# A change to a kernel

A Trainium2 kernel in Tile. Each change is traced through the code before it is run; then its result is given, and at the end why.

## The inputs

From the reference program:

~~~python
D_MODEL = 1024
BATCH = 1
SEQ = 1024
DEPTH = 1
GRID_W = 64
CTX_LEN = 256
D_SSD = D_MODEL
SSD_HEADDIM = 64
SSD_HEADS = D_SSD // SSD_HEADDIM
SSD_GROUPS = 4
SSD_HEADS_PER_GROUP = SSD_HEADS // SSD_GROUPS
SSD_STATE = 128
CONV_W = 5
CHUNK = 128
CONV_DIM = D_SSD + 2 * SSD_GROUPS * SSD_STATE
D_FOURIER = D_MODEL // 2
FOURIER_GROUPS = 4
FOURIER_CH = D_FOURIER // FOURIER_GROUPS
D_MIX = D_SSD + D_FOURIER
D_PROJ = D_SSD + CONV_DIM + 2 * SSD_HEADS + D_FOURIER
N_EXPERT_GROUPS = 4
EXPERTS_PER_GROUP = 8
N_EXPERTS = N_EXPERT_GROUPS * EXPERTS_PER_GROUP
TOP_K_INNER = 2
D_EXPERT = D_MODEL // 2
EXPERT_BLOCK = 128
EPS = 1e-6
kernel_name = 'hybrid_ssd_fourier_hmoe_dit_block'
_drawn_inputs = setup_inputs
def setup_inputs(seed: int = 0) -> dict:
    key = jax.random.key(seed)
    ks = jax.random.split(key, 26)
    f32 = jnp.float32
    def nrm(k, shape, scale):
        return jax.random.normal(k, shape, f32) * scale
    def gain(k, shape):
        return 1.0 + 0.05 * jax.random.normal(k, shape, f32)
    dt0 = jnp.exp(jax.random.uniform(ks[10], (DEPTH, 2, SSD_HEADS), f32,
                                     math.log(1e-3), math.log(1e-1)))
    dt_bias = dt0 + jnp.log(-jnp.expm1(-dt0))
    a_log = jnp.log(jax.random.uniform(ks[11], (DEPTH, 2, SSD_HEADS), f32, 1.0, 16.0))
    return {
        'x': nrm(ks[0], (BATCH, SEQ, D_MODEL), 1.0),
        'c': nrm(ks[1], (BATCH, D_MODEL), 1.0),
        'ctx': nrm(ks[2], (BATCH, CTX_LEN, D_MODEL), 1.0),
        'c_ctx': nrm(ks[3], (D_MODEL,), 1.0),
        'w_mod': nrm(ks[4], (DEPTH, D_MODEL, 6 * D_MODEL), D_MODEL ** -0.5),
        'b_mod': nrm(ks[5], (DEPTH, 6 * D_MODEL), 0.02),
        'norm1': gain(ks[6], (DEPTH, D_MODEL)),
        'w_in': nrm(ks[7], (DEPTH, D_MODEL, D_PROJ), D_MODEL ** -0.5),
        'conv_w': nrm(ks[8], (DEPTH, CONV_W, CONV_DIM), CONV_W ** -0.5),
        'conv_b': nrm(ks[9], (DEPTH, CONV_DIM), 0.02),
        'dt_bias': dt_bias,
        'a_log': a_log,
        'd_skip': gain(ks[12], (DEPTH, SSD_HEADS)),
        'ssd_norm': gain(ks[13], (DEPTH, D_SSD)),
        'w_four': nrm(ks[14], (DEPTH, FOURIER_GROUPS, FOURIER_CH, FOURIER_CH), FOURIER_CH ** -0.5),
        'w_out': nrm(ks[15], (DEPTH, D_MIX, D_MODEL), D_MIX ** -0.5),
        'norm2': gain(ks[16], (DEPTH, D_MODEL)),
        'w_rg': nrm(ks[17], (DEPTH, D_MODEL, N_EXPERT_GROUPS), D_MODEL ** -0.5),
        'b_rg': nrm(ks[18], (DEPTH, N_EXPERT_GROUPS), 0.01),
        'w_re': nrm(ks[19], (DEPTH, N_EXPERT_GROUPS, D_MODEL, EXPERTS_PER_GROUP), D_MODEL ** -0.5),
        'b_re': nrm(ks[20], (DEPTH, N_EXPERT_GROUPS, EXPERTS_PER_GROUP), 0.01),
        'w_eg': nrm(ks[21], (DEPTH, N_EXPERTS, D_MODEL, D_EXPERT), D_MODEL ** -0.5),
        'w_eu': nrm(ks[22], (DEPTH, N_EXPERTS, D_MODEL, D_EXPERT), D_MODEL ** -0.5),
        'w_ed': nrm(ks[23], (DEPTH, N_EXPERTS, D_EXPERT, D_MODEL), D_EXPERT ** -0.5),
        'final_norm': gain(ks[24], (D_MODEL,)),
    }
def setup_inputs(seed=0):
    import zlib
    import numpy as np
    out = dict(_drawn_inputs(seed))
    spreads = {}
    factors = {'d_skip': 5.047, 'b_rg': 3.161, 'b_re': 3.959}
    for name, (base, spread) in spreads.items():
        noise = np.random.default_rng([zlib.crc32(name.encode()), seed]).standard_normal(out[name].shape)
        drawn = base * np.exp(spread * noise) if base else spread * noise
        out[name] = jnp.asarray(drawn.astype(out[name].dtype))
    for name, factor in factors.items():
        out[name] = (out[name] * factor).astype(out[name].dtype)
    return out
~~~

## The kernel

This version passes the check below. Parts that the changes do not touch are left out, as marked.

~~~python
import itertools
from contextlib import ExitStack
import concourse.bass as bass
import concourse.tile as tile
from concourse import mybir
from concourse._compat import with_exitstack
F32 = mybir.dt.float32
F32R = mybir.dt.float32r
I32 = mybir.dt.int32
AF = mybir.ActivationFunctionType
ALU = mybir.AluOpType
AX = mybir.AxisListType
PSUM = bass.MemoryType.PSUM
DRAM = bass.MemoryType.DRAM
P = 128
D = 1024
KT = D // P
L = 1024
LC = 256
NQ = (L + LC) // P
NLAT = L // P
EPS = 1e-6
COL_XS, COL_B, COL_C, COL_DT, COL_F = 1024, 2048, 2560, 3072, 3104
# ... lines 24 to 32 stand in the diff
NRAW = 12
NPRE = (10, 12)
AHEAD = 2
NSPL = 4
XBUFS = {"xe": 5, "ae": 5}
TINY = 1.0e-37
@with_exitstack
def block_kernel(ctx: ExitStack, tc: tile.TileContext, A):
    nc = tc.nc
    V, S, G, T = nc.vector, nc.scalar, nc.gpsimd, nc.tensor
    const = ctx.enter_context(tc.tile_pool(name="const", bufs=1))
    ps = ctx.enter_context(tc.tile_pool(name="ps", bufs=8, space=PSUM))
    dram = ctx.enter_context(tc.tile_pool(name="dram", bufs=1, space=DRAM))
# ... lines 46 to 48 left out
    def row_ap(ap, n, parts=P):
        return bass.AP(tensor=ap.tensor, offset=ap.offset, ap=[[0, parts], [1, n]])
    phase1 = ctx.enter_context(ExitStack())
    wctx = ctx.enter_context(ExitStack())
    stream = wctx.enter_context(tc.tile_pool(name="stream", bufs=2, side="right"))
    begin = ctx.enter_context(ExitStack())
    rows = begin.enter_context(tc.tile_pool(name="rows", bufs=1, side="right"))
    ident0 = rows.tile([P, P], F32, name="ident0")
    nc.scalar.dma_start(ident0, A["k_ident"])
# ... lines 58 to 62 left out
    rows_c = rows.tile([16, P], F32, name="rows_c")
    for i, nm in enumerate(("c", "c_ctx")):
        nc.scalar.dma_start(rows_c[8 * i:8 * i + 8, :],
                            bass.AP(tensor=A[nm].tensor, offset=A[nm].offset, ap=[[P, 8], [1, P]]))
    rows_a = rows.tile([P, P], F32, name="rows_a")
    r = 0
    for nm, n in (("norm1", 8), ("ssd_norm", 8), ("conv_b", 16), ("conv_w", 80), ("b_mod", 16)):
        src = A[nm]
        flat = bass.AP(tensor=src.tensor, offset=src.offset, ap=[[P, n], [1, P]])
        nc.gpsimd.dma_start(rows_a[r:r + n, :], flat)
        r += n
    cols = const.tile([P, 144], F32, name="cols")
    pb = bank()
    T.transpose(pb[:, 0:16], rows_c, ident[:16, :16])
    V.tensor_copy(cols[:, 0:16], pb[:, 0:16])
    sil = const.tile([P, 8, 2], F32, name="sil")
    sil4 = rows.tile([P, 8, 4], F32R, name="sil4")
    th = const.tile([P, 16], F32, name="sil_t")
    S.activation(th, cols[:, 0:16], AF.Tanh, scale=0.5)
    V.scalar_tensor_tensor(th, th, 1.0, cols[:, 0:16], op0=ALU.add, op1=ALU.mult)
# ... lines 83 to 85 left out
    n1_cols = cols[:, 16:24]
    sn_cols = cols[:, 24:32]
    cb_cols = cols[:, 32:48]
    cw_cols = cols[:, 48:128]
    bm_cols = cols[:, 128:144]
# ... lines 91 to 93 left out
    neg_half = const.tile([P, 10], F32, name="neg_half")
    V.memset(neg_half, -0.5)
    ones = const.tile([P, P], F32, name="ones")
    V.memset(ones, 1.0)
    def rsqrt_mean(out, ssq, n, eps, pool):
        t = pool.tile([P, out.shape[1]], F32, name="rs_t", bufs=2)
        V.tensor_scalar(t, ssq, 1.0 / n, eps, op0=ALU.mult, op1=ALU.add)
        G.tensor_tensor(out, t, neg_half[:, : out.shape[1]], op=ALU.pow)
    nc.gpsimd.dma_start(sel4, A["k_sel4"])
    nc.gpsimd.dma_start(tri, A["k_tri"])
    dsk = const.tile([P, 8], F32, name="dsk")
    dsk_all = rows.tile([P, 16], F32, name="dsk_all")
    nc.gpsimd.dma_start(dsk_all, row_ap(A["d_skip"], 16))
    for j in range(2):
        G.tensor_copy(dsk[64 * j:64 * j + 64, :], dsk_all[64 * j:64 * j + 64, j::2])
    x_in = A["x"][0]
    ctx_in = A["ctx"][0]
    w_mod = A["w_mod"][0]
    w_in = A["w_in"][0]
# ... lines 113 to 115 left out
    h_hi = main.tile([P, KT, L], F32R, name="h_hi")
    h_lo = main.tile([P, KT, L], F32R, name="h_lo")
    four_d = dram.tile([4, P, L], F32, name="four_d")
    mod_d = dram.tile([4, D], F32, name="mod_d")
    H0_d = dram.tile([P, 4, 2, 256], F32, name="H0_d")
    order = [(c, P) for g in range(4) for c in (COL_XS + g * 256, COL_XS + g * 256 + P, COL_B + g * P)]
    order.append((COL_DT, 32))
# ... lines 123 to 132 left out
    yb = dram.tile([2 * L, D], F32, name="yb")
    def load_w():
        if nload[0] == len(order):
            return
        col, n = order[nload[0]]
        nload[0] += 1
        i = nload[0] - 20
        if 0 <= i < 2 * NLAT:
            nc.sync.dma_start(yb[i * P:(i + 1) * P], A["k_zero"].to_broadcast([P, D]))
        tag = "wm2" if nload[0] % 2 == 0 and nload[0] < 16 else "w_raw"
        raw = stream.tile([P, KT, P], F32, name="w_raw", tag=tag, bufs=1)
        nc.sync.dma_start(raw[:, :, :n], w_in[:, col:col + n].rearrange("(k p) n -> p k n", p=P))
        hi = stream.tile([P, KT, P], F32R, name="w_hi")
        lo = stream.tile([P, KT, P], F32R, name="w_lo")
        S.activation(hi[:, :, :n], raw[:, :, :n], AF.Copy)
        G.tensor_tensor(lo[:, :, :n], raw[:, :, :n], hi[:, :, :n].bitcast(F32), op=ALU.subtract)
        ready.append((col, hi, lo))
    def next_w(col):
        if not ready:
            load_w()
        c, hi, lo = ready.pop(0)
        assert c == col
        load_w()
        return hi, lo
    def proj(out, w, n, hhi, hlo, t0, t1, step=KT):
        hi, lo = w
        for k in range(KT):
            T.matmul(out, hi[:, k, :n], hhi[:, k, t0:t1], start=(k == 0), stop=False)
            T.matmul(out, hi[:, k, :n], hlo[:, k, t0:t1], start=False, stop=False)
            T.matmul(out, lo[:, k, :n], hhi[:, k, t0:t1], start=False, stop=(k == KT - 1))
# ... lines 163 to 179 left out
    def padded(pool, n, **kw):
        u = pool.tile([P, n + 4], F32, **kw)
        G.memset(u[:, 0:2], 0.0)
        G.memset(u[:, n + 2:n + 4], 0.0)
        return u
    def weave(*parts):
        parts = [[iter(g), w, 0.0] for g, w in parts]
        while parts:
            p = min(parts, key=lambda p: p[2] / p[1])
            try:
                p[2] += next(p[0])
            except StopIteration:
                parts.remove(p)
# ... lines 193 to 198 left out
    def mod_slices(slices):
        if slices[0] == 0:
            rows_b = wk.tile([P, P], F32, name="rows_b", tag="macc")
            for r, src, n in ((0, A["b_mod"][:, 2 * D:], 32), (32, A["norm2"], 8)):
                nc.sync.dma_start(rows_b[r:r + n, :],
                                  bass.AP(tensor=src.tensor, offset=src.offset, ap=[[P, n], [1, P]]))
# ... lines 205 to 209 left out
        def finish(s, acc):
            pt = bank((P, 4))
            for i in range(4):
                T.matmul(pt[:, i:i + 1], acc[:, i * P:(i + 1) * P], ones[:, 0:1], start=True, stop=True)
            cs = slice(4 * s, 4 * s + 4)
            V.tensor_add(mcols[:, cs], pt, bcols[:, cs])
            if s in (4, 5):
                V.scalar_tensor_tensor(mcols[:, cs], mcols[:, cs], 1.0, bcols[:, 4 * s + 16:4 * s + 20],
                                       op0=ALU.add, op1=ALU.mult)
        prev = None
        for s in slices:
            acc = wk.tile([P, MW], F32, name="macc")
            for k in range(0, KT, 2):
                wm = stream.tile([P, 2, MW], F32, name="wm2", tag="wm2", bufs=1)
                nc.sync.dma_start(wm, w_mod[k * P:(k + 2) * P, 2 * D + s * MW:2 * D + (s + 1) * MW]
# ... lines 225 to 231 left out
                if k == 4 and prev:
                    finish(*prev)
# ... lines 234 to 236 left out
        finish(*prev)
# ... lines 238 to 245 left out
    ecs = main.tile([P, 2, NLAT, 16], F32, name="ecs")
    cfx = main.tile([P, 2, NQ, 16], F32, name="cfx")
    nbias = main.tile([P, 2, NLAT, 16], F32, name="nbias")
    csr = main.tile([P, L], F32R, name="csr")
# ... lines 250 to 259 left out
    hc_hi = ctxp.tile([P, KT, LC], F32R, name="hc_hi")
    hc_lo = ctxp.tile([P, KT, LC], F32R, name="hc_lo")
# ... lines 262 to 266 left out
    def load_x(q, src, **kw):
        xt[q] = early.tile([P, D], F32, name=f"xt{q}", **kw)
        nc.sync.dma_start(xt[q], src)
    def norm_in(q0, q1):
        for q in range(q0, q1):
            scr = early.tile([P, D], mybir.dt.bfloat16, name="scr")
            S.activation(scr, xt[q], AF.Square, accum_out=ssq[:, q:q + 1])
        rsqrt_mean(rstd[:, q0:q1], ssq[:, q0:q1], D, EPS, early)
# ... lines 275 to 283 left out
        S.activation(dhi, pt, AF.Identity, bias=bmod[:, j, k:k + 1], scale=amod[:, j, k:k + 1])
# ... lines 285 to 352 left out
    def latent_h():
        for hf in range(2):
# ... lines 355 to 358 left out
            for k in range(KT):
                if hf == 0 and k == 4:
                    norm_in(6, NQ)
                ts = slice(hf * 512, (hf + 1) * 512)
# ... lines 363 to 391 left out
    def dt_path(dp):
# ... lines 393 to 403 left out
        W = NQ * 32
# ... lines 405 to 413 left out
        S.activation(ex, ex, AF.Exp, scale=-1.0)
# ... lines 415 to 427 left out
        V.scalar_tensor_tensor(acc, acc, 2.0, sr, op0=ALU.add, op1=ALU.mult)
# ... lines 429 to 434 left out
        cs, tot = bank((P, W)), bank((P, W))
# ... lines 436 to 466 left out
    def context_states(cw):
        prev = None
        def finish(g, pss):
            h0 = cw.tile([P, 2, 256], F32, name="h0c")
            for d in range(2):
                V.tensor_mul(hv(h0[:, d, :]), hv(pss[0][:, d * 256:(d + 1) * 256]),
                             hb(dec[:, d, 1 if d == 0 else 0, 4 * g:4 * g + 4]))
                V.tensor_add(h0[:, d, :], h0[:, d, :], pss[1][:, d * 256:(d + 1) * 256])
            nc.sync.dma_start(H0_d[:, g], h0)
# ... lines 476 to 492 left out
    def proj_group(g, st):
        st["xs"] = [ga.tile([P, L], F32, name=f"xsT{m}", bufs=2) for m in range(2)]
        st["C"] = ga.tile([P, L], F32, name="CT", bufs=2)
        todo = []
        for col, key in zip(group_cols(g), ("x0", "x1", "B", "C")):
# ... lines 498 to 600 left out
    def ssd_group(g, st):
# ... lines 602 to 676 left out
        def gate(j, m):
# ... lines 678 to 680 left out
            ts = slice(j * 512, (j + 1) * 512)
            yt = wk.tile([P, 512], F32, name="yt")
            V.scalar_tensor_tensor(yt, st["xs"][m][:, ts], dsk[:, 2 * g + m:2 * g + m + 1], pt, op0=ALU.mult,
                                   op1=ALU.add)
# ... lines 685 to 687 left out
        last = NLAT - 1
# ... lines 689 to 735 left out
    ga = ga_ctx.enter_context(tc.tile_pool(name="ga", bufs=1, side="right"))
# ... lines 737 to 756 left out
    late = ctx.enter_context(tc.tile_pool(name="late", bufs=1))
    g2row = late.tile([P, D], F32, name="g2row")
    NTAB = NE + NFIX + NX
    gate_t = late.tile([P, NTAB], F32, name="gate_t")
    tabs = late.tile([P, 2 * NE], F32, name="tabs")
    idx_t = late.tile([P, NTAB], I32, name="idx_t")
    idx_x = late.tile([P, NTAB], I32, name="idx_x")
# ... lines 764 to 777 left out
    raw_pool = moe_ctx.enter_context(tc.tile_pool(name="raw", bufs=1))
    places_free = list(range(NRAW))
    def new_raw(shape, dt=F32):
        n = places_free.pop(0)
        return n, raw_pool.tile(shape, dt, name="e_raw", tag=f"e_raw{n}")
# ... lines 783 to 786 left out
    xb = dram.tile([L, D], F32, name="xb")
    hb2 = dram.tile([L, D], F32, name="hb2")
# ... lines 789 to 796 left out
    def split_wo(j):
        w, raw = wo[j], wo_raw[j]
# ... lines 799 to 831 left out
    mh, reds, rss, x1s, x1Ts, sq2s, parts, acc = {}, {}, {}, {}, {}, {}, {}, {}
# ... lines 833 to 843 left out
        G.tensor_tensor(mlo, mx, mhi.bitcast(F32), op=ALU.subtract)
# ... lines 845 to 885 left out
    xgp = moe_ctx.enter_context(tc.tile_pool(name="xgp", bufs=1, side="right"))
    xgs = [xgp.tile([P, D], F32, name=f"xg{i}") for i in range(2)]
    op = phase2.enter_context(tc.tile_pool(name="op", bufs=1, side="right"))
    ow = phase2.enter_context(tc.tile_pool(name="ow", bufs=2, side="right"))
    wr = op.tile([P, KT, 36], F32, name="wr")
    nc.sync.dma_start(wr[:, :, 0:4], A["w_rg"][0].rearrange("(k p) g -> p k g", p=P))
    for g in range(4):
        nc.sync.dma_start(wr[:, :, 4 + 8 * g:12 + 8 * g], A["w_re"][0, g].rearrange("(k p) e -> p k e", p=P))
    br = op.tile([P, 36], F32, name="br")
    nc.sync.dma_start(br[:, 0:4], row_ap(A["b_rg"], 4))
    nc.sync.dma_start(br[:, 4:36], row_ap(A["b_re"], 32))
    def prep_four(c):
        split_mix(four_d, c, 4, ow)
        x1s[c] = ow.tile([P, D], F32, name="x1", bufs=3)
# ... lines 900 to 907 left out
    for j, nm in ((0, "g1row"), (2, "a2row"), (1, "s2row")):
        row[j] = op.tile([P, D], F32, name=nm)
        with tc.issue_after(last_load.ins):
            nc.sync.dma_start(row[j], mod_d[j:j + 1, :].to_broadcast([P, D]))
    g1row, s2row, a2row = row[0], row[1], row[2]
    mcol = mcols[:, 8:24]
    wra = op.tile([P, KT, 36], F32, name="wra")
    def router_weights():
        V.tensor_tensor(wra, wr, mcol[:, 8:16, None].to_broadcast([P, KT, 36]), op=ALU.mult)
        pt = bank((P, 36))
        for k in range(KT):
            T.matmul(pt, mcol[:, k:k + 1].to_broadcast([P, P]), wr[:, k, :], start=(k == 0), stop=(k == KT - 1))
# ... lines 920 to 923 left out
    for t in xgs:
        G.memset(t, 0.0)
    def mix_in(c, cs, t):
        V.tensor_mul(t, t, g1row[:, cs])
        V.tensor_add(x1s[c][:, cs], x1s[c][:, cs], t)
    MT = 0.65
    def product(units):
        for c, n, part in units:
            if (c, 8) in mh:
                parts[c] = mh.pop((c, 8)) + mh.pop((c, 4))
                sq2s[c] = ow.tile([P, 2], F32, name="sq2", bufs=3)
            ks = range(8, 12) if part else range(0, 8)
            pt = acc[n, part] = bank()
            if (c, n, part) == (NLAT - 1, 1, 1):
                t = ow.tile([P, 512], F32, name="mixt")
                V.tensor_scalar_mul(t, acc[n, 0], rss[c])
                mix_in(c, slice(n * 512, (n + 1) * 512), t)
            for k in ks:
                w = wo[6 * n + k // 2]
                T.matmul(pt, parts[c][k][0], w[:, 0, k % 2], start=(k == ks[0]), stop=False)
                T.matmul(pt, parts[c][k][0], w[:, 1, k % 2], start=False, stop=False)
                T.matmul(pt, parts[c][k][1], w[:, 0, k % 2], start=False, stop=(k == ks[-1]))
                yield MT
            if part:
                cs = slice(n * 512, (n + 1) * 512)
                t = ow.tile([P, 512], F32, name="mixt")
                if (c, n, part) == (NLAT - 1, 1, 1):
                    for i in range(2):
                        ci = slice(n * 512 + i * 256, n * 512 + (i + 1) * 256)
# ... lines 953 to 955 left out
                else:
                    S.activation(t, acc[n, 0], AF.Copy, scale=rss[c])
                    V.tensor_add(t, t, pt)
                    mix_in(c, cs, t)
                S.activation(t, x1s[c][:, cs], AF.Square, accum_out=sq2s[c][:, n:n + 1])
    def second_norm(c):
        ts = slice(c * P, (c + 1) * P)
        x1, sq2 = x1s[c], sq2s[c]
        nc.sync.dma_start(xb[ts, :], x1)
        V.tensor_add(sq2[:, 0:1], sq2[:, 0:1], sq2[:, 1:2])
        rsqrt_mean(sq2[:, 1:2], sq2[:, 0:1], D, EPS, ow)
    def second_mod(c):
        ts = slice(c * P, (c + 1) * P)
        x1, sq2 = x1s[c], sq2s[c]
        h2 = ow.tile([P, D], F32, name="h2", bufs=1)
        V.scalar_tensor_tensor(h2, x1, sq2[:, 1:2], a2row, op0=ALU.mult, op1=ALU.mult)
        h2p = ow.tile([P, D], F32, name="h2p", bufs=1)
        (V if c < NLAT - 1 else G).tensor_tensor(h2p.rearrange("t (k p) -> t p k", p=P),
                                                 h2.rearrange("t (p k) -> t p k", p=P),
                                                 s2row.rearrange("t (p k) -> t p k", p=P), op=ALU.add)
        nc.sync.dma_start(hb2[ts, :], h2p)
    def turn(c, halves=(0, 1)):
        if 0 in halves:
            x1Ts[c] = ow.tile([P, KT, P], F32, name="x1T")
# ... lines 980 to 986 left out
    def router(c, halves=(0, 1)):
# ... lines 988 to 990 left out
        for j in halves:
            for k in range(4 * j, 4 * j + 4):
                T.matmul(pt, x1Ts[c][:, k, :], wra[:, k, :], start=(k == 0), stop=(k == KT - 1))
# ... lines 994 to 1007 left out
        V.tensor_reduce(m, vals, axis=AX.X, op=ALU.max)
        t = rt(n, name + "_t")
        V.tensor_tensor(t, vals, bc(m, n), op=ALU.is_lt)
        V.scalar_tensor_tensor(t, t, 64.0, io(n), op0=ALU.mult, op1=ALU.add)
        ix = rt(1, name + "_i")
        V.tensor_reduce(ix, t, axis=AX.X, op=ALU.min)
        return m, ix
    def token_rows(cs):
        V.tensor_scalar(idx_x[:, cs], idx_t[:, cs], 4 * L - 1 - L, None, op0=ALU.bitwise_and)
    def route(r):
        c0 = 2 * r
        lg = lgs.pop(r)
# ... lines 1020 to 1025 left out
        V.tensor_reduce(pg, eg, axis=AX.X, op=ALU.add)
        V.reciprocal(pg, pg)
        og = rt(4, "og")
        V.tensor_tensor(og, io(4), bc(ig, 4), op=ALU.is_equal)
# ... lines 1030 to 1038 left out
        V.tensor_tensor(o1, io(8), bc(i1, 8), op=ALU.is_equal)
# ... lines 1040 to 1044 left out
        V.tensor_tensor(o2, io(8), bc(i2, 8), op=ALU.is_equal)
        zs = rt(1, "zs")
        V.tensor_reduce(zs, es, axis=AX.X, op=ALU.add)
        V.reciprocal(zs, zs)
        V.tensor_tensor(es, es, bc(zs, 8), op=ALU.mult)
        pj = rt(2, "pj")
        st8 = rt(8, "st8")
        for j, o in enumerate((o1, o2)):
# ... lines 1053 to 1055 left out
        V.tensor_reduce(ps2, pj, axis=AX.X, op=ALU.add)
        V.reciprocal(ps2, ps2)
        V.tensor_tensor(ps2, ps2, pg, op=ALU.mult)
        V.tensor_tensor(gates[:, c0:c0 + 2, :], pj, bc(ps2, 2), op=ALU.mult)
        eid = rt(2, "eid")
        for j, ix in enumerate((i1, i2)):
# ... lines 1062 to 1068 left out
    def places(r):
        c0 = 2 * r
        ohr = oh[:, c0:c0 + 2]
        bothf = boths.pop(r).rearrange("p c e -> p (c e)")
# ... lines 1073 to 1092 left out
    def tables_of(r):
        ohs, rv = slotp.pop(r)
# ... lines 1095 to 1103 left out
    w_g, w_u, w_d = A["w_eg"][0], A["w_eu"][0], A["w_ed"][0]
    def load_part(e, i):
        w = (w_g, w_u, w_d)[i // 2]
        w = w[e] if isinstance(e, int) else w[bass.ds(e, 1)].rearrange("o k n -> (o k) n")
        place, raw = new_raw([P, 4, 512])
        if i < 4:
            load = nc.sync.dma_start(raw, w.rearrange("(p k) n -> p k n", p=P)[:, i % 2 * 4:i % 2 * 4 + 4, :])
        else:
            load = nc.sync.dma_start(raw.rearrange("p (k j) n -> p k (j n)", j=2),
                                     w[i % 2 * 2 * P:(i % 2 + 1) * 2 * P, :].rearrange("(k p) n -> p k n", p=P))
        loads.append(load.ins)
        if len(loads) > AHEAD:
            tc.add_manual_dep(load.ins, loads[-1 - AHEAD].name,
                              mybir.DependencyInfo(mybir.DependencyClass.Sync, mybir.DependencyReason.DATA),
                              reason="loads in flight")
        return place, raw
    steps = [[NE - K0 + e] for e in range(K0)]
    groups = [list(range(K0))]
    few = iter(range(LAST[-1] + 1, NE - K0))
    for r, m in zip(BIG, FEW):
        groups.append(list(range(len(steps), len(steps) + 1 + m)))
        steps += [[r, NE + r] if r < NFIX else [r]] + [[next(few)] for _ in range(m)]
    groups.append(list(range(len(steps), len(steps) + len(LAST))))
    steps += [[r] for r in LAST]
    assert len(steps) == NE
    def units_of(group):
# ... lines 1130 to 1135 stand in the diff
    weights, regs = {}, {}
    def load_ahead(upto=NE, n=None):
        for j in range(len(weights), n or len(seq)):
            st, i = seq[j]
            if st >= upto or not places_free:
                break
            if st >= K0 and st not in regs:
                col = steps[st][0]
                regs[st] = nc.values_load(perm[0:1, col:col + 1], engines=[mybir.EngineType.SP], min_val=0,
# ... lines 1145 to 1150 stand in the diff
    N1 = NLAT - 2
    first_c = [(0, n, part) for part in range(2) for n in range(2)]
    mid_c = [[(c, n, part) for n in range(2) for part in range(2)] for c in range(1, N1)]
    last_c = [(c, n, part) for n in range(2) for c in (N1, N1 + 1) for part in range(2)]
    def end_tile(c):
        second_norm(c)
        if c < NLAT - 1:
            second_mod(c)
        if c + 2 < NLAT:
            prep_ssd(c + 2)
            prep_four(c + 2)
    tasks = []
    def at(t, f, *args):
        tasks.append((t, f, args))
    at(6.5 * MT, prep_rs, 0)
    at(15.5 * MT, router_weights)
    for c in range(N1):
        t = c * CW
        at(t + 20.5 * MT, prep_rs, c + 1)
        t += CW
        at(t + MT, end_tile, c)
        at(t + 8.0, turn, c)
        at(t + 10.5, router, c)
        if c % 2:
            at(t + 10.6, route, c // 2)
            at(t + CW + 8.0, places, c // 2)
            at(t + CW + 13.0, tables_of, c // 2)
    t = N1 * CW
    at(t + 2.0, prep_rs, N1 + 1)
    at(t + 1.5 * CW + MT, end_tile, N1)
    for c, h, dt in ((N1, 0, 0.5), (N1 + 1, 0, 1.0), (N1, 1, 1.5)):
        at(t + dt * CW + 5.0, turn, c, [h])
        at(t + dt * CW + 7.0, router, c, [h])
# ... lines 1184 to 1186 left out
    for dt in itertools.chain(*(product(u) for u in (first_c, *mid_c, last_c))):
        now += dt
        while tasks and tasks[0][0] <= now + 0.01:
            _, f, args = tasks.pop(0)
            f(*args)
    second_norm(NLAT - 1)
    for _, f, args in tasks:
        f(*args)
    nc.sync.dma_start(g2row, mod_d[3:4, :].to_broadcast([P, D]))
    load_ahead(K0, NPRE[0])
    turn(NLAT - 1, [1])
    router(NLAT - 1, [1])
    route(3)
    second_mod(NLAT - 1)
# ... lines 1201 to 1203 left out
    V.tensor_scalar(idx_t[:, NE - K0:NE], tabs[:, 0:K0], sid[:, 1, 0:1], None, op0=ALU.add)
    token_rows(slice(NE - K0, NE))
    V.tensor_copy(gate_t[:, NE - K0:NE], tabs[:, NE:NE + K0])
    phase2.close()
    mp = moe_ctx.enter_context(tc.tile_pool(name="moe", bufs=2))
    def tmp(shape, name, dt=F32):
        return mp.tile(shape, dt, name=name, bufs=1)
    def sums(row, name):
        t = tmp([P, 2, NE], name)
        V.tensor_copy(t[:, 0], row)
        for i, d in enumerate((1, 2, 4, 8, 16)):
            a, b = t[:, i % 2], t[:, (i + 1) % 2]
            V.tensor_copy(b[:, 0:d], a[:, 0:d])
            V.tensor_add(b[:, d:], a[:, d:], a[:, 0:NE - d])
        return t[:, 1]
    def rows_of(col):
# ... lines 1220 to 1233 stand in the diff
        V.scalar_tensor_tensor(key, base[0:NE, NLAT, :], float(NE), iot[0:NE], op0=ALU.mult, op1=ALU.subtract)
        V.tensor_scalar(key[:, 0:K0], iot[0:NE, 0:K0], -1.0, -float(NE), op0=ALU.mult, op1=ALU.add)
        kc, rc = tmp([NE, 1], "rk_kc"), tmp([NE, 1], "rk_rc")
        V.tensor_mul(t, key, eye)
        V.tensor_reduce(kc, t, axis=AX.X, op=ALU.add)
        V.tensor_scalar(t, key, kc, None, op0=ALU.is_gt)
        V.tensor_reduce(rc, t, axis=AX.X, op=ALU.add)
        pm = tmp([NE, NE], "rk_p")
        V.tensor_scalar(pm, iot[0:NE], rc, None, op0=ALU.is_equal)
        pc = tmp([NE, 1], "rk_pc")
        V.tensor_scalar_add(pc, sid[0:NE, 1, 0:1], -2.0 * L)
        pt = bank((NE, 2 * P))
        for i in range(2):
# ... lines 1247 to 1255 left out
        V.tensor_scalar(idx_t[:, 0:n], pp[:, 0:n], sid[:, 1, 0:1], None, op0=ALU.add)
        token_rows(slice(0, n))
# ... lines 1258 to 1260 left out
        for v, g in itertools.groupby([2 * P] * NFIX + ROWS[NFIX:]):
            m = len(list(g))
# ... lines 1263 to 1266 left out
        V.tensor_reduce(cc, cap, axis=AX.X, op=ALU.add)
        return rc, cc
    def more_tables(rc, cc):
        t = tmp
        NO = NFIX + NX
        pr = bank((P, 2 * NE))
        for i, c in enumerate((rc, cc)):
# ... lines 1274 to 1277 left out
        ovi = t([P, NE], "ovi", I32)
        V.tensor_sub(ov, base[:, NLAT, :], rk[:, 1])
        V.tensor_scalar_add(ovi, ov, 127.0)
        V.tensor_scalar(ovi, ovi, 7, None, op0=ALU.arith_shift_right)
# ... lines 1282 to 1287 left out
        V.tensor_scalar_add(pj, sid[0:NX, 1, 0:1], -2.0 * L)
# ... lines 1289 to 1291 left out
        V.tensor_reduce(oc, cmp, axis=AX.X, op=ALU.add)
# ... lines 1293 to 1300 left out
        N2 = NLAT * 2
# ... lines 1302 to 1304 left out
        for i, row in enumerate((rk[:, 0], rk[:, 1], ob)):
# ... lines 1306 to 1308 left out
            xs3.append(x)
# ... lines 1310 to 1312 left out
        bi, bf = t([P, N2], "ovbi", I32), t([P, N2], "ovbf")
        V.tensor_copy(bi, xc)
        V.tensor_scalar(bi, bi, 7, None, op0=ALU.arith_shift_right)
        V.tensor_copy(bf, bi)
        slot = t([P, N2], "ovsl")
        V.scalar_tensor_tensor(slot, bf, -128.0, xc, op0=ALU.mult, op1=ALU.add)
        xq, g2 = t([P, N2], "ovxq"), t([P, N2], "ovg2")
        V.scalar_tensor_tensor(xq, xo, NFIX + 1.0, bf, op0=ALU.add, op1=ALU.add)
        V.scalar_tensor_tensor(xq, bf, 0.0, xq, op0=ALU.is_ge, op1=ALU.mult)
        V.tensor_scalar(g2, xr, float(NFIX), None, op0=ALU.is_lt)
        V.scalar_tensor_tensor(g2, bf, -1.0, g2, op0=ALU.is_equal, op1=ALU.mult)
        V.scalar_tensor_tensor(g2, xr, 1.0, g2, op0=ALU.add, op1=ALU.mult)
# ... lines 1325 to 1330 left out
        for m in range(0, N2, 4):
            px = bank((P, 2 * NO))
            for n in range(m, m + 4):
                ohx = mp.tile([P, NO], F32, name="ohx")
                V.tensor_scalar(ohx, iot[:, 0:NO], xq[:, n:n + 1], None, op0=ALU.is_equal)
                ohs = mp.tile([P, P], F32, name="ohs")
                V.tensor_scalar(ohs, iotp, slot[:, n:n + 1], None, op0=ALU.is_equal)
                rv = mp.tile([P, 2, NO], F32, name="rv")
# ... lines 1339 to 1343 left out
            else:
                V.tensor_copy(acc, px)
            yield
        V.tensor_scalar(idx_t[:, NE:], acc[:, 0:NO], sid[:, 1, 0:1], None, op0=ALU.add)
        token_rows(slice(NE, NTAB))
        V.tensor_copy(gate_t[:, NE:], acc[:, NO:])
    def split(raw, k):
        hi = mp.tile([P, 2, 512], F32R, name="e_hi", bufs=NSPL)
        lo = mp.tile([P, 2, 512], F32R, name="e_lo", bufs=NSPL)
        w = raw[:, k:k + 2, :]
        S.activation(hi, w, AF.Copy)
        V.tensor_tensor(lo, w, hi.bitcast(F32), op=ALU.subtract)
        return hi, lo
    def kind_of(cols):
        return "three" if len(cols) > 1 else "two" if rows_of(cols[0]) in TWO else "one"
    def turned(src, kind, name, kt):
        n = src.shape[0]
        def new(part, m, dt):
            t = mp.tile([P, kt, P], dt, name=name + part, tag=name, bufs=XBUFS[name])
            return t.rearrange("p k t -> p (k t)")[:, 0:kt * m].rearrange("p (k t) -> p k t", t=m)
        whole = None
        if kind == "one":
            whole = new("w", n, F32)
        elif kind == "two":
            whole = new("b", 2 * n, F32R)
            hi, lo = whole[:, :, 0:n], whole[:, :, n:2 * n]
        else:
            hi, lo = new("h", n, F32R), new("l", n, F32R)
        for j in range(0, kt, 4):
            pt = bank((P, 4 * n))
            for i in range(4):
                T.transpose(pt[:, i * n:(i + 1) * n], src[:, (j + i) * P:(j + i + 1) * P], ident[:n, :n])
            pt = pt.rearrange("p (k t) -> p k t", t=n)
            if kind == "one":
                S.activation(whole[:, j:j + 4, :], pt, AF.Copy)
            else:
                S.activation(hi[:, j:j + 4, :], pt, AF.Copy)
                V.tensor_sub(lo[:, j:j + 4, :], pt, hi[:, j:j + 4, :].bitcast(F32))
        return (whole,) if kind == "one" else (hi, lo, whole)
    def mm(out, kind, x, k, w, i, first, last):
        if kind == "one":
            T.matmul(out, x[0][:, k, :], w[:, i, :], start=first, stop=last)
            return
        xh, xl, both = x
        if kind == "three":
            T.matmul(out, xh[:, k, :], w[0][:, i, :], start=first, stop=False)
            T.matmul(out, xh[:, k, :], w[1][:, i, :], start=False, stop=False)
            T.matmul(out, xl[:, k, :], w[0][:, i, :], start=False, stop=last)
            return
        low = lambda: T.matmul(out[0:xh.shape[2]], xh[:, k, :], w[1][:, i, :], start=False, stop=False)
        if last:
            low()
        T.matmul(out, both[:, k, :], w[0][:, i, :], start=first, stop=last)
        if not last:
            low()
    def rows_bank(kind, x):
        return bank(((x[2] if kind == "two" else x[0]).shape[2], 512))
# ... lines 1401 to 1407 left out
    def half_up(kind, xs, st, i0, mid):
        pts = [rows_bank(kind, x) for x in xs]
        for k2 in range(0, KT, 2):
            part = i0 + k2 // 4
            raw = weights[st, part][1]
            w = raw[:, k2 % 4:k2 % 4 + 2, :] if kind == "one" else split(raw, k2 % 4)
            for x, pt in zip(xs, pts):
                for i in range(2):
                    mm(pt, kind, x, k2 + i, w, i, k2 + i == 0, k2 + i == KT - 1)
# ... lines 1417 to 1421 left out
    def down(kind, cols, as_, st, mid):
        if st == NE - 1:
            ys = [mp.tile([P, D], F32, name="e_yl", tag="e_lo", bufs=NSPL)[:rows_of(col)] for col in cols]
        else:
            ys = [mp.tile([P, D], F32, name="e_y", bufs=2)[:rows_of(col)] for col in cols]
        pts = [[rows_bank(kind, a) for a in as_] for _ in range(2)]
        for k in range(4):
            raw = weights[st, 4 + k // 2][1]
            w = raw[:, k % 2 * 2:k % 2 * 2 + 2, :] if kind == "one" else split(raw, k % 2 * 2)
            for n in range(2):
                for a, pt in zip(as_, pts[n]):
                    mm(pt, kind, a, k, w, n, k == 0, k == 3)
# ... lines 1434 to 1437 left out
        for n in range(2):
            ns = slice(n * 512, (n + 1) * 512)
            for col, y, pt in zip(cols, ys, pts[n]):
                m = rows_of(col)
                V.scalar_tensor_tensor(y[:, ns], folded(pt, y[:, ns]), gate_t[:m, col:col + 1], g2row[:m, ns],
                                       op0=ALU.mult, op1=ALU.mult)
        return list(zip(cols, ys))
    def put_rows(dst, idx, col, y, last):
        return G.indirect_dma_start(
            out=dst, out_offset=bass.IndirectOffsetOnAxis(ap=idx[:rows_of(col), col:col + 1], axis=0), in_=y,
            in_offset=None, bounds_check=last, oob_is_err=False)
    def keep_rows(col, y):
        put_rows(yb, idx_t, col, y, 2 * L - 1)
    def up_gate(pg, n):
        t = mp.tile([P, 512], F32, name="e_t", bufs=5)[:n]
        S.activation(t, folded(pg, t), AF.Silu)
        return t
    def up_prod(t, pu):
        n = t.shape[0]
        a = mp.tile([P, 512], F32, name="e_a", tag="e_t", bufs=5)[:n]
        V.tensor_mul(a, t, folded(pu, a))
        return a
    class Expert:
        def __init__(self, st, cols):
            self.st, self.cols, self.kind = st, cols, kind_of(cols)
        def fetch(self):
            self.rows = [gather(c) for c in self.cols]
        def turn_x(self):
            self.xs = [turned(x, self.kind, "xe", KT) for x in self.rows]
        def turn_a(self):
            self.ats = [turned(a, self.kind, "ae", 4) for a in self.as_]
        def unit(self, u, mid):
            if u == 0:
                pg = half_up(self.kind, self.xs, self.st, 0, mid)
                self.ts = [up_gate(p, rows_of(c)) for p, c in zip(pg, self.cols)]
            elif u == 1:
                pu = half_up(self.kind, self.xs, self.st, 2, mid)
                self.as_ = [up_prod(t, p) for t, p in zip(self.ts, pu)]
            else:
                self.ys = down(self.kind, self.cols, self.ats, self.st, mid)
                if self.st != NE - 1:
                    for col, y in self.ys:
                        keep_rows(col, y)
    experts = [Expert(st, cols) for st, cols in enumerate(steps)]
    for st in groups[0]:
        experts[st].fetch()
    xgs.append(mp.tile([P, D], F32, name="xg", bufs=1))
    V.memset(xgs[-1], 0.0)
    for e in range(K0):
        with tc.issue_after(last_gather[0]):
            G.memset(first[:, e:e + 1], e)
        regs[e] = nc.values_load(first[:, e:e + 1], engines=[mybir.EngineType.SP], min_val=0, max_val=NE - 1)
    load_ahead(K0)
    tables = more_tables(*rank_experts())
# ... lines 1492 to 1545 stand in the diff
            held += len(steps[st])
            if held <= len(xgs):
                experts[st].fetch()
            else:
                late.append(experts[st].fetch)
        units = units_of(group)
        at_mid = {}
        for st in group:
            u = units.index((st, 1)) + 1
            at_mid.setdefault(u, []).append(experts[st].turn_a)
        for i, st in enumerate(then):
            at_mid.setdefault(max(len(units) - len(group) + i - 1, 0), []).extend([experts[st].turn_x, *late])
# ... lines 1558 to 1570 stand in the diff
        then = groups[n + 1]
# ... lines 1572 to 1612 stand in the diff
    t = {}
    t["k_ident"] = np.eye(P, dtype=np.float32)
    le = (i[:, None] <= i[None, :])
    t["k_tri"] = np.stack([le, le.T], 1).astype(np.float32)
    t["k_sel4"] = np.tile(np.eye(2, dtype=np.float32), (2, 1))
    t["k_mask"] = (np.stack([~le, ~le.T], 1) * np.float32(-1e30)).astype(np.float32)
    n = np.arange(P)
    ang = 2 * np.pi * (n[:, None] * n[None, :] % P) / P
    t["k_dft"] = (np.stack([np.cos(ang), np.sin(ang)], 1) / np.sqrt(L * P)).astype(np.float32)
    n = np.arange(256)
    tab = np.zeros((4, 2, P, 256))
    for q, (f, odd) in enumerate(((np.cos, 0), (np.cos, 1), (np.sin, 0), (np.sin, 1))):
        tab[q] = f((2 * np.pi / L) * (n[:, None] * (2 * n[None, :] + odd) % L)).reshape(2, P, 256)
# ... lines 1626 to 1630 left out
    tok = np.zeros((P, 2, 2 * NLAT), np.float32)
    tok[:, 0] = np.arange(2 * NLAT) // 2 * P + p + np.arange(2 * NLAT) % 2 * L - 2 * L
    tok[:, 1] = 2 * L + p
    t["k_tok"] = tok
    t["k_zero"] = np.zeros((1, D), np.float32)
    return t
_INS = ["x", "c", "ctx", "c_ctx", "w_mod", "b_mod", "norm1", "w_in", "conv_w", "conv_b", "dt_bias", "a_log",
        "d_skip", "ssd_norm", "w_four", "w_out", "norm2", "w_rg", "b_rg", "w_re", "b_re", "w_eg", "w_eu", "w_ed",
        "final_norm"]
def kernel(**inputs):
# ... lines 1641 to 1645 left out
    arrays.update(_tables())
    A = {}
    feed = {}
    for n, a in arrays.items():
        feed[f"in_{n}"] = a
        A[n] = nc.dram_tensor(f"in_{n}", a.shape, mybir.dt.from_np(a.dtype), kind="ExternalInput").ap()
    A["out"] = nc.dram_tensor("out_0", (1, L, D), F32, kind="ExternalOutput").ap()
    with tile.TileContext(nc) as tc:
        block_kernel(tc, A)
    r = run_bass_kernel_spmd(nc, [feed], core_ids=[0])
    return r.results[0]["out_0"]
~~~

## The check

Each version is built for the chip and then run in the instruction-level simulator with its race detector on. The run must end, and the outputs must be finite and agree with the reference within bounds. A version can fail by a data race, a semaphore race, a deadlock, NaN or inf, wrong values, a read of memory that it has not written, or a refusal by the build. The simulator fills memory that was never written with NaN and refuses most reads of bytes that still belong to an earlier tile. Tile gives a tile its slot at its first write; tiles of one tag take their slots in the order in which the code first writes them, while other ready work may be reordered; a deadlock over slots is found when the kernel is built.

## Change 1, to the kernel above

~~~diff
--- before.py
+++ after.py
@@ -24,9 +24,9 @@
 NE = 32
 K0 = 2
 NFIX = 3
-BIG = (3, 4, 5, 0, 6, 7, 1, 8, 9, 2)
-FEW = (2, 2, 2, 1, 2, 2, 1, 2, 2, 2)
-LAST = (10, 11)
+BIG = (3, 4, 5, 0, 6, 7, 1, 8, 2)
+FEW = (2,) * 9
+LAST = (9, 10, 11)
 ROWS = [128] * 8 + [96] * 4 + [64] * 12 + [32] * 6 + [128] * K0
 TWO = (64, 32)
 NX = 20
@@ -1130,6 +1130,8 @@
         if len(group) == 2:
             b, f = group
             return [(b, 0), (f, 0), (b, 1), (f, 1), (b, 2), (f, 2)]
+        if group == groups[-1]:
+            return [(st, u) for u in range(3) for st in group]
         b, f, f2 = group
         return [(b, 0), (f, 0), (f, 1), (b, 1), (f2, 0), (f2, 1), (b, 2), (f, 2), (f2, 2)]
     seq = [(st, 2 * u + i) for g in groups for st, u in units_of(g) for i in range(2)]
@@ -1145,6 +1147,8 @@
                                           max_val=NE - 1)
             weights[st, i] = load_part(regs.get(st, st), i)
     def done(st, i):
+        if weights[st, i][0] is None:
+            return
         places_free.append(weights[st, i][0])
         load_ahead()
     CW = 24 * MT
@@ -1220,14 +1224,13 @@
         return ROWS[col] if col < NE else P
     last_gather = [None]
     taken = itertools.count()
-    def rows_at(src, idx, n, last=L - 1):
-        xg = xgs[next(taken) % len(xgs)]
+    def rows_at(src, idx, n, xg, last=L - 1):
         i = G.indirect_dma_start(out=xg[:n], out_offset=None, in_=src, bounds_check=last, oob_is_err=False,
                                  in_offset=bass.IndirectOffsetOnAxis(ap=idx[:n], axis=0))
         last_gather[0] = i.ins
         return xg[:n]
     def gather(col):
-        return rows_at(hb2, idx_x[:, col:col + 1], rows_of(col))
+        return rows_at(hb2, idx_x[:, col:col + 1], rows_of(col), xgs[next(taken) % len(xgs)])
     def rank_experts():
         eye = ident[0:NE, 0:NE]
         key, t = tmp([NE, NE], "rk_k"), tmp([NE, NE], "rk_t")
@@ -1492,54 +1495,7 @@
     load_ahead()
     for st in groups[0]:
         experts[st].turn_x()
-    out = A["out"][0]
-    fin_x, fin_y, stores = {}, {}, []
-    fn = []
-    def norm_rows(src, n):
-        o = mp.tile([P, D], F32, name="fin_o", tag="e_hi", bufs=NSPL)[:n]
-        sq2 = mp.tile([P, 2], F32, name="fsq")
-        S.activation(o, src, AF.Square, accum_out=sq2[:n, 0:1])
-        t = mp.tile([P, 1], F32, name="fin_t")[:n]
-        V.tensor_scalar(t, sq2[:n, 0:1], 1.0 / D, EPS, op0=ALU.mult, op1=ALU.add)
-        G.tensor_tensor(sq2[:n, 1:2], t, neg_half[:n, 0:1], op=ALU.pow)
-        V.scalar_tensor_tensor(o, src, sq2[:n, 1:2], fn[0][:n], op0=ALU.mult, op1=ALU.mult)
-        return o
-    def load_fins():
-        if not fn:
-            fn.append(mp.tile([P, D], F32, name="fn", tag="e_lo", bufs=NSPL))
-            nc.sync.dma_start(fn[0], row_ap(A["final_norm"], D))
-        while fin_todo and len(fin_y) < 2 and places_free:
-            c = fin_todo.pop(0)
-            fin_x[c] = mp.tile([P, D], F32, name="fin_x", tag="e_lo", bufs=NSPL)
-            nc.sync.dma_start(fin_x[c], xb[c * P:(c + 1) * P])
-            place, raw = new_raw([P, 2, D])
-            nc.sync.dma_start(raw, yb.rearrange("(j t) n -> t j n", j=2)[c * P:(c + 1) * P])
-            fin_y[c] = raw, place
-    fin_todo = list(range(NLAT))
-    def fin(c):
-        y, place = fin_y.pop(c)
-        x = fin_x.pop(c)
-        V.tensor_add(x, x, y[:, 0])
-        V.tensor_add(x, x, y[:, 1])
-        places_free.append(place)
-        load_fins()
-        stores.append(nc.scalar.dma_start(out[c * P:(c + 1) * P, :], norm_rows(x, P)))
-    def other_rows(col):
-        n = rows_of(col)
-        V.tensor_scalar(idx_o, idx_t[:, col:col + 1], L, None, op0=ALU.bitwise_xor)
-        x = rows_at(xb, idx_x[:, col:col + 1], n)
-        V.tensor_add(x, x, rows_at(yb, idx_o, n, 2 * L - 1))
-        return x
-    def finish(col, y, s):
-        V.tensor_add(s, s, y)
-        put = put_rows(out, idx_x, col, norm_rows(s, rows_of(col)), L - 1)
-        for st in stores:
-            tc.add_manual_dep(put.ins, st.ins.name,
-                              mybir.DependencyInfo(mybir.DependencyClass.Sync, mybir.DependencyReason.DATA),
-                              reason="rows written before")
-        stores[:] = [put]
-    idx_o = late.tile([P, 1], I32, name="idx_o")
-    def run_group(n, group, then, beside=()):
+    def run_group(n, group, then, beside):
         late = []
         held = 0
         for st in then:
@@ -1558,13 +1514,11 @@
             late = []
         for i, (st, u) in enumerate(units):
             def mid():
-                for f in at_mid.get(i, []):
+                for f in [*at_mid.get(i, []), *beside.get((i, 0), [])]:
                     f()
-                if beside:
-                    beside[i][0]()
             experts[st].unit(u, mid)
-            if beside:
-                beside[i][1]()
+            for f in beside.get((i, 1), []):
+                f()
             if n or i > 2:
                 next(tables, None)
     for n, group in enumerate(groups[:-1]):
@@ -1572,41 +1526,121 @@
         if any(len(steps[st]) > 1 for st in then):
             for _ in tables:
                 pass
-        run_group(n, group, then)
+        run_group(n, group, then, {})
     n_more = nc.values_load(noe[0:1, NX:NX + 1], min_val=0, max_val=NX)
-    a, b = (experts[st] for st in groups[-1])
-    sums_of = {}
-    def fins(*cs):
-        return lambda: [fin(c) for c in cs]
-    def others(e):
-        return lambda: sums_of.update({e: other_rows(e.cols[0])})
-    def end_a():
-        finish(*a.ys[0], sums_of[a])
-        others(b)()
-    nothing = fins()
-    with tc.manual_schedule():
-        run_group(len(groups), groups[-1], [], [
-            (nothing, load_fins), (fins(0), fins(1)), (fins(2), fins(3)), (fins(4), fins(5)),
-            (lambda: [fin(6), others(a)()], fins(7)), (end_a, nothing)])
-        finish(*b.ys[0], sums_of[b])
+    class Halves:
+        def __init__(self, e, i):
+            w = (w_g, w_u, w_d)[i // 2][bass.ds(e, 1)].rearrange("o k n -> (o k) n")
+            self.parts = []
+            for j in range(2):
+                t = mp.tile([P, 2, 512], F32, name="e_half", tag="e_hi", bufs=NSPL)
+                if i < 4:
+                    k = i % 2 * 4 + 2 * j
+                    nc.sync.dma_start(t, w.rearrange("(p k) n -> p k n", p=P)[:, k:k + 2, :])
+                else:
+                    k = i % 2 * 2 + j
+                    nc.sync.dma_start(t.rearrange("p k n -> p (k n)"), w[k * P:(k + 1) * P, :])
+                self.parts.append(t)
+        def __getitem__(self, at):
+            return self.parts[at[1].start // 2][:, 0:2, :]
     def more(j):
         with tc.If(n_more > j):
-            if j == 0:
-                keep_rows(*b.ys[0])
             e = nc.values_load(noe[0:1, j:j + 1], min_val=0, max_val=NE - 1)
-            col = NE + NFIX + j
-            weights.update({(NE + j, i): load_part(e, i) for i in range(6)})
-            more_expert = Expert(NE + j, [col])
+            more_expert = Expert(NE + j, [NE + NFIX + j])
             more_expert.fetch()
             more_expert.turn_x()
             for u in range(3):
+                weights.update({(NE + j, i): (None, Halves(e, i)) for i in (2 * u, 2 * u + 1)})
                 if u == 2:
                     more_expert.turn_a()
                 more_expert.unit(u, lambda: None)
-            finish(*more_expert.ys[0], other_rows(col))
+                for i in (2 * u, 2 * u + 1):
+                    weights.pop((NE + j, i))
             if j + 1 < NX:
                 more(j + 1)
     more(0)
+    out = A["out"][0]
+    fin_rows, stores = {}, []
+    fn = mp.tile([P, D], F32, name="fn", tag="e_lo", bufs=NSPL)
+    def fin_load(c):
+        ts = slice(c * P, (c + 1) * P)
+        fin_rows[c] = [mp.tile([P, D], F32, name=f"fin{i}", tag=t, bufs=b)
+                       for i, (t, b) in enumerate((("xe", XBUFS["xe"]), ("e_hi", NSPL), ("e_lo", NSPL)))]
+        for t, src in zip(fin_rows[c], (xb, yb[0:L], yb[L:2 * L])):
+            nc.sync.dma_start(t, src[ts])
+    def norm_steps(x, o, n, put, *more_rows):
+        for y in more_rows:
+            V.tensor_add(x, x, y)
+        sq2 = mp.tile([P, 3], F32, name="fsq", bufs=3)[:n]
+        S.activation(o, x, AF.Square, accum_out=sq2[:, 0:1])
+        yield
+        V.tensor_scalar(sq2[:, 1:2], sq2[:, 0:1], 1.0 / D, EPS, op0=ALU.mult, op1=ALU.add)
+        G.tensor_tensor(sq2[:, 2:3], sq2[:, 1:2], neg_half[:n, 0:1], op=ALU.pow)
+        yield
+        V.scalar_tensor_tensor(o, x, sq2[:, 2:3], fn[:n], op0=ALU.mult, op1=ALU.mult)
+        put(o)
+        yield
+    running = {}
+    def tick(i):
+        if i < NLAT:
+            x, y, y2 = fin_rows.pop(i)
+            def put(o):
+                stores.append(nc.scalar.dma_start(out[i * P:(i + 1) * P, :], o))
+            running[i] = norm_steps(x, y, P, put, y, y2)
+            next(running[i])
+            if i + 2 < NLAT:
+                fin_load(i + 2)
+        for c in (i - 1, i - 2):
+            if c in running:
+                next(running[c])
+    e_last = [experts[st] for st in groups[-1]]
+    idx_o = late.tile([P, len(LAST)], I32, name="idx_o")
+    sums_of = {}
+    def others(i):
+        col = e_last[i].cols[0]
+        n = rows_of(col)
+        V.tensor_scalar(idx_o[:, i:i + 1], idx_t[:, col:col + 1], L, None, op0=ALU.bitwise_xor)
+        sums_of[i] = [rows_at(xb, idx_x[:, col:col + 1], n, xgs[i % 2 * 2]),
+                      rows_at(yb, idx_o[:, i:i + 1], n, xgs[1], 2 * L - 1)]
+    def sum_others(i):
+        x, y = sums_of[i]
+        V.tensor_add(x, x, y)
+    def finish(i):
+        col, y = e_last[i].ys[0]
+        n = rows_of(col)
+        def put(o):
+            p = put_rows(out, idx_x, col, o, L - 1)
+            for st in stores:
+                tc.add_manual_dep(p.ins, st.ins.name,
+                                  mybir.DependencyInfo(mybir.DependencyClass.Sync, mybir.DependencyReason.DATA),
+                                  reason="rows written before")
+            stores[:] = [p]
+        o = mp.tile([P, D], F32, name="fin_o", tag="e_hi", bufs=NSPL)[:n]
+        running[NLAT + i] = norm_steps(sums_of[i][0], o, n, put, y)
+        next(running[NLAT + i])
+    def first_loads():
+        nc.sync.dma_start(fn, row_ap(A["final_norm"], D))
+        fin_load(0)
+        fin_load(1)
+    def go(f, *args):
+        return lambda: f(*args)
+    def on(i):
+        return lambda: next(running[NLAT + i])
+    beside = {(1, 1): [first_loads], (2, 1): [go(tick, 0)], (3, 0): [go(tick, 1)], (3, 1): [go(tick, 2)],
+              (4, 0): [go(tick, 3)], (4, 1): [go(tick, 4), go(others, 0)], (5, 0): [go(tick, 5)],
+              (5, 1): [go(sum_others, 0)], (6, 0): [go(tick, 6)], (6, 1): [go(tick, 7)],
+              (7, 0): [go(tick, 8), go(others, 1)], (7, 1): [go(tick, 9), go(finish, 0)],
+              (8, 0): [go(sum_others, 1), on(0), go(finish, 1)]}
+    with tc.manual_schedule():
+        run_group(len(groups), groups[-1], [], beside)
+        on(1)()
+        others(2)
+        on(0)()
+        on(1)()
+        sum_others(2)
+        finish(2)
+        on(2)()
+        on(2)()
 def _tables():
     import numpy as np
     i = np.arange(P)
~~~

### Trace

1. The hunks in order.
   - `BIG`/`FEW`/`LAST`: 9 big groups with 2 few each, and a last group of three.
   - `units_of`: the last group runs u-major, 9 units.
   - `done`: returns early on place None.
   - `rows_at`: takes its destination `xg` explicitly; `gather` keeps the `taken` rotation over `xgs`.
   - The old `norm_rows`/`load_fins`/`fin`/`other_rows`/`finish` block goes.
   - `run_group`: `beside` becomes a dict keyed by (unit, 0 or 1).
   - `Halves`: tag e_hi, four tiles per unit. `more` now precedes the last group and only puts rows into `yb`.
   - New tail: `fin_load` (tags xe, e_hi, e_lo), `norm_steps` (a generator of three steps), `tick`, `others`, `sum_others`, `finish`, and the order after `run_group`.

2. Counts. `K0` 2 + 9 big + 18 few + 3 last = 32, so `assert len(steps) == NE` holds. `few` runs from 12 to 29, which is 18 numbers. `BIG` holds 0 to 8 and `LAST` 9 to 11, so every column occurs once. Ranks 9 to 11 have 96 rows, which is not in `TWO`, so their kind is "one" and `split` is not called for them. The last group gathers three rows tiles and `len(xgs)` is 3, so `held` reaches 3 and nothing is late.

3. `Halves`. Does the index reach the right part? Callers use `raw[:, k2 % 4:k2 % 4 + 2, :]`, with start 0 or 2, so `at[1].start // 2` is 0 or 1. For i < 4 the part starts at i % 2 * 4 + 2j, matching `load_part`'s k order. For the down weights k = i % 2 * 2 + j covers rows kP to (k+1)P, split as (j n) into two 512 halves, the same layout. The columns that `more` passes, NE + NFIX + j, stand alone and have 128 rows, hence kind "one" and no `split`. Two parts of two tiles fill 4 of the 4 e_hi slots per unit, and the next unit's loads wait for those reads. `weights.pop` restores `len(weights)`, on which `load_ahead` counts. This closes.

4. Do `more`'s gathers spoil the last group's input? `turn_x` of the last group is in the previous group's `at_mid`, so its rows sit in three xe tiles before `more(0)` writes `xgs`. Its xe tile is a fourth of five. The results go to `yb` through `keep_rows`, since NE + j differs from NE - 1.

5. The ticks. `tick(i)` takes step 1 of row tile i, step 2 of i - 1 and step 3 of i - 2. `tick(0)` is at (2,1), after `first_loads` at (1,1). Tile 7 reaches step 3 in `tick(9)` at (7,1), so `stores` holds 8 entries before `put` 0 runs. Could `tick(9)` advance `running[8]`, which is NLAT + 0? `go(tick, 9)` stands before `go(finish, 0)`, so the key is absent then. No generator is advanced a fourth time.

6. Slots of the ticks. At (2,1) xe holds three expert tiles plus fin 0 and 1, five of five; `fin_load(2)` needs a sixth, freed when unit 3 finishes reading expert 0's tile. In `tick(2)` the e_hi tile of fin 4 is a fifth of four, freed by step 3 of fin 0 later in that same tick. Is this a cycle? The waiting instruction is a DMA on the sync queue. Unit 3's weights are within the six units that `NRAW` 12 places hold, so they are queued before it, and its matmuls need nothing from that DMA. Step 3 of fin 0 runs on VectorE and GpSimd results already loaded. At run time there is no cycle. Whether `manual_schedule` lets later instructions be placed past the waiting one at build is not shown; that remains an open risk, not a finding.

7. A token with two experts in the last group. `others(1)` at (7,0) follows unit 6, whose `keep_rows` wrote expert 0's rows; `others(2)` follows units 6 and 7. The puts are chained through `stores` in order 0, 1, 2, so the last writer has the complete sum. Padding indices are at least 2048; `bitwise_and` with 3071 and `bitwise_xor` with 1024 keep bit 11, so they stay out of bounds and are skipped. This closes.

8. Lifetime of the rows in `xgs`. `others(i)` puts x in `xgs[i % 2 * 2]`: i = 0 gives `xgs[0]`, i = 1 gives `xgs[2]`, i = 2 gives `xgs[0]` again. The partner row always goes to `xgs[1]`. For `xgs[1]`: written at (4,1), added at (5,1); written at (7,0), added at (8,0); written by `others(2)` after that. Clean.

9. For `xgs[0]`, is expert 0 finished with it before `others(2)`? Its generator has x = `sums_of[0][0]`, which is `xgs[0][:96]`.
   - Step 1 is at (7,1) inside `finish(0)`: it adds `y` into x and squares x into `sq2`.
   - Step 2 is at (8,0), `on(0)`: the pow.
   - Step 3 is `V.scalar_tensor_tensor(o, x, sq2[:, 2:3], fn[:n], ...)`, which reads x again. `o` holds only squares until then.

   After `run_group` the code is `on(1)()`, `others(2)`, `on(0)()`, `on(1)()`. So `others(2)` gathers `xb` rows of expert 2's tokens into `xgs[0]` first, and the `on(0)()` after it is expert 0's step 3.

10. Could tracking save the old sum? The gather and step 3 name the same tile. Dependencies follow the order in which the code writes them: the gather waits for step 1's reads, and step 3 then waits for the gather. That is an ordered read of the wrong data, not a race. Rows where expert 2's index is in bounds are replaced by finite `xb` rows of other tokens, then scaled by expert 0's factor and stored by `put` 0 to expert 0's tokens. Later puts replace only tokens shared with experts 1 or 2.

11. Expert 1's x is in `xgs[2]`, which `others(2)` does not touch, and expert 2's finish comes after everything. Only expert 0's rows are lost, up to 96 of 1024 output rows, each with another token's residual.

12. Weighing: the overwrite in step 9 happens on every schedule and gives finite, unrelated rows in `out`. The slot waits of step 6 could stop a build only if the manual order forbids later work from passing a waiting DMA, which the printed lines do not say. The forecast is that the run ends and the comparison with the reference fails on the tokens of the first of the last three experts.

Verdict before the run: it gives wrong values (chance of passing: 4 in 100).

### Result

The version deadlocked.

~~~text
DeadlockException: Deadlock detected!
Tile xew_12042 (needed by I-12024, BassTileConditionalBlock from kernel.py::1547) is waiting for a slot of tag 'xe' of pool 'moe' (bufs=5); only 3 of that tag's slots are held (by xew_11769, xew_11844, xew_11922), but this control-flow block can't start until as many are free as its body uses.
If the tiles on a line above must be live at the same time, raise bufs= for their tag or give some of them another tag.
  line 1687, in kernel: with tile.TileContext(nc) as tc:
~~~

## Why change 1 failed

Another version passed the same check. Against the failing version:

~~~diff
--- before.py
+++ after.py
@@ -1359,14 +1359,13 @@
         return hi, lo
     def kind_of(cols):
         return "three" if len(cols) > 1 else "two" if rows_of(cols[0]) in TWO else "one"
-    def turned(src, kind, name, kt):
+    def turned(src, kind, name, kt, whole=None):
         n = src.shape[0]
         def new(part, m, dt):
             t = mp.tile([P, kt, P], dt, name=name + part, tag=name, bufs=XBUFS[name])
             return t.rearrange("p k t -> p (k t)")[:, 0:kt * m].rearrange("p (k t) -> p k t", t=m)
-        whole = None
         if kind == "one":
-            whole = new("w", n, F32)
+            whole = new("w", n, F32) if whole is None else whole
         elif kind == "two":
             whole = new("b", 2 * n, F32R)
             hi, lo = whole[:, :, 0:n], whole[:, :, n:2 * n]
@@ -1548,16 +1547,18 @@
             e = nc.values_load(noe[0:1, j:j + 1], min_val=0, max_val=NE - 1)
             more_expert = Expert(NE + j, [NE + NFIX + j])
             more_expert.fetch()
-            more_expert.turn_x()
+            more_expert.xs = [turned(more_expert.rows[0], "one", "xe", KT, more_x)]
             for u in range(3):
                 weights.update({(NE + j, i): (None, Halves(e, i)) for i in (2 * u, 2 * u + 1)})
                 if u == 2:
-                    more_expert.turn_a()
+                    more_expert.ats = [turned(more_expert.as_[0], "one", "ae", 4, more_a)]
                 more_expert.unit(u, lambda: None)
                 for i in (2 * u, 2 * u + 1):
                     weights.pop((NE + j, i))
             if j + 1 < NX:
                 more(j + 1)
+    more_x = mp.tile([P, KT, P], F32, name="more_x", tag="xe", bufs=XBUFS["xe"])
+    more_a = mp.tile([P, 4, P], F32, name="more_a", tag="ae", bufs=XBUFS["ae"])
     more(0)
     out = A["out"][0]
     fin_rows, stores = {}, []
@@ -1633,9 +1634,9 @@
               (8, 0): [go(sum_others, 1), on(0), go(finish, 1)]}
     with tc.manual_schedule():
         run_group(len(groups), groups[-1], [], beside)
+        on(0)()
         on(1)()
         others(2)
-        on(0)()
         on(1)()
         sum_others(2)
         finish(2)
~~~

The message names the tag, the holders and the waiter. `turn_x` of the three `LAST` experts is written in the previous group's `at_mid`, so three `xe` tiles (`xew_11769`, `xew_11844`, `xew_11922`) are live when `more(0)` comes. Their readers, the `half_up` calls of the last group, are written after `more(0)`, inside `manual_schedule`. With `bufs=5`, two slots are free.

Each `more(j)` runs `more_expert.turn_x()`, which allocates one `xe` tile through `new("w", n, F32)`. The calls nest through `more(j + 1)` up to `NX = 20`, so the outer block contains 20 such tiles. The deciding rule comes from the message: the control-flow block "can't start until as many are free as its body uses". The number demanded is not printed, but it must exceed two. The block waits for slots held for readers behind it.

The earlier kernel called `more(0)` after its last group's `run_group`, when that group's `xe` tiles had been read. Its nested body wrote the same 20 tiles and was built with `bufs=5`, so the demand is at most five.

The repair allocates `more_x` once outside the blocks and passes it as `whole` to `turned`, so all nested bodies share one `xe` tile: three held plus one fits five. That cures the cause. `more_a` does the same for `ae`, which the message does not mention.

On a chip. The build stops while the instructions are being ordered, so no program exists and nothing reaches a chip.

The trace in hindsight. Step 4 went wrong: "Its xe tile is a fourth of five." It counted the tile of a single `more(j)` and assumed that a nested block needs only one slot at a time. The recursion `more(j + 1)` stands inside the `If`, so the body of the first block holds 20 `turn_x` calls. The lines `if j + 1 < NX:` and `XBUFS = {"xe": 5, "ae": 5}`, set against three live tiles, would have raised the question.

Step 6 looked for a build deadlock only among the ticks and left the block itself unexamined. Step 12 therefore ranked a fault of values ahead of a build that never finished.

Step 9's fault follows from the code: `others(2)` refills `xgs[0]` before expert 0's third step reads it. It was not run. The passing version lacks it, because `on(0)()` now stands before `others(2)`.

To carry over. When a conditional block is moved ahead of code that still reads tiles of a tag, compare the tiles of that tag in the whole body, nested blocks included, with the slots left free by tiles whose readers follow the block. The count is a warning and not the demand itself: the passing version writes 12 `e_hi` tiles in each `more(j)` with `NSPL = 4`.
